# A change to a kernel

A Trainium2 kernel in raw Bass. Each change is traced through the code before it is run; then its result is given, and at the end why.

## The inputs

From the reference program:

~~~python
D_MODEL = 1024
BATCH = 1
SEQ = 512
DEPTH = 2
DEC_BATCH = 8
DEC_SEQ = 16
PAST_LEN = 512
CHUNK = 64
N_META = 16
N_MIXERS = 2
N_GLA = (DEPTH + 1) // 2
N_CONV = DEPTH // 2
GLA_HEADS = 4
GLA_DK = D_MODEL // 2 // GLA_HEADS
GLA_DV = D_MODEL // GLA_HEADS
GLA_HK = GLA_HEADS * GLA_DK
GLA_HV = GLA_HEADS * GLA_DV
GLA_GATE_RANK = 16
GLA_TAU = 16.0
GLA_IN = 2 * GLA_HK + 2 * GLA_HV + GLA_GATE_RANK
CONV_W = 3
D_FF = 2816
EPS = 1e-6
kernel_name = "hybrid_gla_shortconv_convffn_stream_step"
_drawn_inputs = setup_inputs
def setup_inputs(seed: int = 0) -> dict:
    key = jax.random.key(seed)
    ks = jax.random.split(key, 24)
    def nrm(k, shape, scale):
        return jax.random.normal(k, shape, jnp.float32) * scale
    D, F2 = D_MODEL, 2 * D_FF
    return {
        "x_prompt": nrm(ks[0], (BATCH, SEQ, D), 1.0),
        "x_sample": nrm(ks[1], (DEC_BATCH, DEC_SEQ, D), 1.0),
        "state_gla": nrm(ks[2], (N_GLA, DEC_BATCH, GLA_HEADS, GLA_DK, GLA_DV), 1.0),
        "cache_conv": nrm(ks[3], (N_CONV, DEC_BATCH, CONV_W - 1, D), 1.0),
        "cache_ffn": nrm(ks[4], (DEPTH, DEC_BATCH, CONV_W - 1, F2), 1.0),
        "meta": nrm(ks[5], (N_META, D), 1.0),
        "norm_mix": 1.0 + nrm(ks[6], (DEPTH, D), 0.05),
        "norm_ffn": 1.0 + nrm(ks[7], (DEPTH, D), 0.05),
        "norm_final": 1.0 + nrm(ks[8], (D,), 0.05),
        "gla_w_in": nrm(ks[9], (N_GLA, D, GLA_IN), D ** -0.5),
        "gla_w_gate_up": nrm(ks[10], (N_GLA, GLA_GATE_RANK, GLA_HK), GLA_GATE_RANK ** -0.5),
        "gla_b_gate": nrm(ks[11], (N_GLA, GLA_HK), 0.1),
        "gla_head_gain": 1.0 + nrm(ks[12], (N_GLA, GLA_HEADS, GLA_DV), 0.05),
        "gla_w_out": nrm(ks[13], (N_GLA, GLA_HV, D), GLA_HV ** -0.5),
        "sc_w_in": nrm(ks[14], (N_CONV, D, 3 * D), D ** -0.5),
        "sc_conv_w": nrm(ks[15], (N_CONV, CONV_W, D), CONV_W ** -0.5),
        "sc_w_out": nrm(ks[16], (N_CONV, D, D), D ** -0.5),
        "ffn_w_up": nrm(ks[17], (DEPTH, D, F2), D ** -0.5),
        "ffn_conv_w": nrm(ks[18], (DEPTH, CONV_W, F2), CONV_W ** -0.5),
        "ffn_conv_b": nrm(ks[19], (DEPTH, F2), 0.01),
        "ffn_w_down": nrm(ks[20], (DEPTH, D_FF, D), D_FF ** -0.5),
    }
def setup_inputs(seed=0):
    import zlib
    import numpy as np
    out = dict(_drawn_inputs(seed))
    spreads = {}
    factors = {'ffn_conv_b': 5.579}
    for name, (base, spread) in spreads.items():
        noise = np.random.default_rng([zlib.crc32(name.encode()), seed]).standard_normal(out[name].shape)
        drawn = base * np.exp(spread * noise) if base else spread * noise
        out[name] = __import__('jax').numpy.asarray(drawn.astype(out[name].dtype))
    for name, factor in factors.items():
        out[name] = (out[name] * factor).astype(out[name].dtype)
    return out
~~~

## The kernel

This version passes the check below. Parts that the changes do not touch are left out, as marked.

~~~python
import concourse.bass as bass
from concourse import mybir
F32 = mybir.dt.float32
F32R = mybir.dt.float32r
U8 = mybir.dt.uint8
I32 = mybir.dt.int32
ALU = mybir.AluOpType
ACT = mybir.ActivationFunctionType
AX = mybir.AxisListType
P = 128
D = 1024
KT = D // P
PROMPT = 16 + 512
SEQS, SLEN = 8, 16
SAMPLE = SEQS * SLEN
TOK = PROMPT + SAMPLE
HALF = TOK // 2
HP = PROMPT // 2
HEADS, DV = 4, 256
CH = 128
NCH = PROMPT // CH
TAIL = NCH * CH
FF = 2816
FT = FF // P
ZT = 2 * FT
PADDED = 2 + PROMPT + SEQS * (2 + SLEN)
SB = 2 + PROMPT
SW = 2 + SLEN
YN = PADDED - 2
LAST = PROMPT
ZW = LAST + (1 + SEQS) * SW
BANK = 512
RING = 4
TAU = 16.0
LEVELS = [1, 2, 4, 8, 16, 32, 64]
N_UNITS = 2 * HEADS + 16 + 8 + 2 * (ZT + FT) + 24 + 8
GROUPS = FT // 2
TRIPS = (GROUPS - 3) // 2
RING_TURNS = 3
MIX_G = 4
C_NORM, C_BGATE, C_GAIN = 0, 40, 44
C_SCW, C_FFN = 52, 76
C_CCACHE = C_FFN + 2 * ZT * 4
C_EVEN = C_CCACHE + KT * 16
C_ODD, C_EPS, C_HALF_EPS = C_EVEN + 1, C_EVEN + 2, C_EVEN + 3
N_PAR = C_EVEN + 4
EPS = 1e-6
ROOT_ORDER = [("norm", 0)] + [("head_norm", h) for h in range(HEADS)] + [("norm", n) for n in range(1, 5)]
class SlotPlan:
    def __init__(self):
        self.used = [0] * RING
        self.next = 0
        self.steps = {}
    def straight(self, *names):
        for name in names:
            p = self.next % RING
            self.steps[name] = (p, self.used[p], 0)
            self.used[p] += 1
            self.next += 1
    def loop(self, names, trips):
        per = [0] * RING
        where = [(self.next + j) % RING for j in range(len(names))]
        for p in where:
            per[p] += 1
        seen = [0] * RING
        for name, p in zip(names, where):
            self.steps[name] = (p, self.used[p] + seen[p], per[p])
            seen[p] += 1
        for p in range(RING):
            self.used[p] += trips * per[p]
        self.next += len(names)
    def at(self, name, i=0):
        p, base, per = self.steps[name]
        return p, (base + per * i if per else base)
def plan_slots():
# ... lines 76 to 87 left out
        if h:
            s.straight(("head_norm", h - 1))
        if h + 1 < HEADS:
            s.straight(("kT", h + 1))
        s.straight(("o", h, 0), ("o", h, 1))
    s.straight(("head_norm", HEADS - 1))
    s.straight(*[("w_out", m) for m in range(KT)])
    for layer in range(2):
        if layer == 1:
            for g in range(MIX_G):
                for j in range(6):
                    s.straight(("mix", g, j))
                    if g == 0 and j == 1:
                        s.straight(("norm", 2))
                if g:
                    s.straight(*[("mix_out", g - 1, m) for m in range(KT)])
            s.straight(*[("mix_out", MIX_G - 1, m) for m in range(KT)])
        s.straight(("z", layer, 0, 0), ("z", layer, 0, 1), ("norm", 1 + 2 * layer),
                   ("z", layer, 0, 2), ("z", layer, 0, 3))
        s.straight(*[("z", layer, 1, j) for j in range(4)])
        body = []
        for g in range(2):
            body += [("down", layer, g, m) for m in range(KT)] + [("z", layer, 2 + g, j) for j in range(4)]
        s.loop(body, TRIPS)
        s.straight(*[("down", layer, 8, m) for m in range(KT)])
        s.straight(*[("z", layer, 10, j) for j in range(4)])
        s.straight(*[("down", layer, 9, m) for m in range(KT)])
        s.straight(*[("down", layer, 10, m) for m in range(KT)])
    s.straight(("norm", 4))
    return s
def build(nc, x_in, w_in, wgd_in, wgu_in, par_in, reset_in, mask_in, s0_in, zc_in,
# ... lines 119 to 121 left out
    at = [base]
    def sb(name, shape, dt=F32, offset=None, size=None):
        if offset is not None:
            return nc.alloc_sbuf_tensor_at(name, shape, dt, offset=offset)
        n = 4
        for d in shape[1:]:
            n *= d
        t = nc.alloc_sbuf_tensor_at(name, shape, dt, offset=at[0])
        at[0] += (n + 31) // 32 * 32
        return t
# ... lines 132 to 141 left out
    rstd = sb("rstd", [P, TOK])
    ones = sb("ones", [P, P])
# ... lines 144 to 154 left out
    AT = sb("AT", [P, HEADS, TOK])
    spare = at[0]
    osq = sb("osq", [P, 2, TOK])
# ... lines 158 to 166 left out
    sq0 = sb("sq0", [P, KT, TOK], offset=b_at)
# ... lines 168 to 187 left out
    hh = sb("hh", [P, TOK])
# ... lines 189 to 192 left out
    sq = sb("sq", [P, KT, TOK])
    zc = sb("zc", [P, 2 * ZT, 16])
    zl = sb("zl", [P, 2 * ZT, 18])
    cl = sb("cl", [P, KT, 18])
    zp = sb("zp", [P, 4, ZW])
    at[0] = max(at[0], gla_end)
    assert at[0] <= nc.sbuf_top
    ps = nc.alloc_psum_tensor("ps", [P, RING, 2 * BANK], F32)
    names = ["par_in", "gla_in", "wgd_done", "hi_done", "lo_done", "units_used", "consts",
             "xs_hi", "xs_lo", "sq_done", "sum_done", "log_done", "root_done", "soft_done", "mask_in", "d_done", "e_done",
             "lev_done", "r_silu", "dec_done", "chain_stored", "osq_done", "osum_done", "o_done", "x_back",
             "zc_in", "pads_in", "y_done", "zl_saved", "gate_silu", "g_done", "cpads_in", "cy_done",
             "cl_saved", "out_done", "written", "tables_out"]
    sem = {n: nc.alloc_semaphore(n) for n in names}
    filled = [nc.alloc_semaphore(f"filled{i}") for i in range(RING)]
    freed = [nc.alloc_semaphore(f"freed{i}") for i in range(RING)]
    landed = [nc.alloc_semaphore(f"landed{i}") for i in range(RING)]
    x_in_s = [nc.alloc_semaphore(f"x_in{i}") for i in range(KT)]
    snew_stored = [nc.alloc_semaphore(f"snew_stored{i}") for i in range(2)]
    s0_in_s = [nc.alloc_semaphore(f"s0_in{i}") for i in range(2)]
    def two(ap):
        return ap.rearrange("p (h t) -> p h t", h=2)
    def slot(p, n=HALF):
        return ps[:, p, :].rearrange("p (h t) -> p h t", h=2)[:, :, 0:n]
    def blocks(ap, n):
        return ap.rearrange("p (n t) -> p n t", t=n)
    def norm_col(n, m):
        return par[:, C_NORM + 8 * n + m:C_NORM + 8 * n + m + 1]
    block = nc.Block()
    block.__enter__()
    @block.sync
    def _(sp):
        sp.dma_start(raw[:, 0, :, :], w_in[0]).then_inc(landed[0], 16)
        sp.dma_start(par[:, :], par_in).then_inc(sem["par_in"], 16)
        for k in range(KT):
            sp.dma_start(x[:, k, :], x_in[:, k, :]).then_inc(x_in_s[k], 16)
            if k % 2 and k // 2 + 1 < RING:
                sp.dma_start(raw[:, k // 2 + 1, :, :], w_in[k // 2 + 1]).then_inc(landed[k // 2 + 1], 16)
        with sp.Fori(0, N_UNITS // RING - 1) as i:
            for j in range(RING):
                sp.wait_ge(sem["lo_done"], RING * i + j + 1)
                sp.dma_start(raw[:, j, :, :], w_in[bass.ds(RING * i + (RING + j), 1)]
                             .rearrange("u p m n -> p (u m) n")).then_inc(landed[j], 16)
    @block.gpsimd
    def _(pool):
        pool.memset(ones[:, :], 1.0)
        pool.memset(ident[:, :], 0.0)
        pool.drain()
        pool.affine_select(out=ident[:, :], in_=ident[:, :], compare_op=ALU.not_equal, fill=1.0, base=0,
                           pattern=[[-1, P]], channel_multiplier=1).then_inc(sem["consts"], 1)
        def low(j, done):
            pool.wait_ge(sem["hi_done"], done)
            pool.tensor_tensor(wl[:, j, :, :], raw[:, j, :, :], wh[:, j, :, :].bitcast(F32),
                               ALU.subtract).then_inc(sem["lo_done"], 1)
        pool.wait_ge(sem["lo_done"], 1)
        for j in range(1, RING):
            low(j, j + 1)
        with pool.Fori(0, N_UNITS // RING - 1) as i:
            for j in range(RING):
                low(j, RING * i + (RING + j + 1))
    @block.tensor
    def _(pe):
        unit = [0]
        def open_slot(step, i=0):
            p, n = slots.at(step, i)
            if not (isinstance(n, int) and n == 0):
                pe.wait_ge(freed[p], n)
            return p
        def copied(step):
            p, n = slots.at(step)
            pe.wait_ge(freed[p], n + 1)
        def weights(n_ready):
            pe.wait_ge(sem["lo_done"], n_ready)
        def project(step, hi, lo, n_ready, ring, cut, i=0, release=1, before=None):
            p = open_slot(step, i)
            weights(n_ready)
            halves = ((0, 0, cut), (BANK, cut, TOK))
            for k in range(KT):
                if before:
                    before(k)
                for w, v in ((wh, hi), (wh, lo), (wl, hi)):
                    for c, a, z in halves:
                        first = k == 0 and w is wh and v is hi
                        mm = pe.matmul(ps[:, p, c:c + z - a], w[:, ring, k, :], v[:, k, a:z], start=first,
                                       stop=(k == KT - 1 and w is wl))
                        if k == 0 and w is wh and v is hi and c and release:
                            mm.then_inc(sem["units_used"], release)
            mm.then_inc(filled[p], 1)
        def project_down(step, f0, n_ready, rings, i=0, release=1, g_count=None):
            weights(n_ready)
            pe.wait_ge(sem["g_done"], g_count)
            for m in range(KT):
                p = open_slot(step(m), i)
                for f in range(2):
                    for w, v in ((wh, gh), (wh, gl), (wl, gh)):
                        for c, a in ((0, 0), (BANK, HALF)):
                            mm = pe.matmul(ps[:, p, c:c + HALF], w[:, rings[f], m, :], v[:, f0 + f, a:a + HALF],
                                           start=(f == 0 and w is wh and v is gh), stop=(f == 1 and w is wl))
                            if m == 0 and f == 0 and w is wh and v is gh and c:
                                mm.then_inc(sem["units_used"], release)
                mm.then_inc(filled[p], 1)
        def norm_sum(n):
            p = open_slot(("norm", n))
            pe.wait_ge(sem["sum_done"], n + 1)
            src = osq[:, 0, :] if n == 0 else hh
            for c, a in ((0, 0), (BANK, HALF)):
                mm = pe.matmul(ps[:, p, c:c + HALF], ones[:, :], src[:, a:a + HALF], start=True, stop=True)
            mm.then_inc(filled[p], 1)
        n_unit = 0
        def x_ready(n):
            return lambda k: pe.wait_ge(sem["xs_lo"], KT * n + k + 1)
        pe.wait_ge(sem["consts"], 1)
        for h in range(HEADS):
            for j, kind in enumerate("kq"):
                project((kind, h), xh, xl, n_unit + 1, n_unit % RING, HALF, release=1 if n_unit else 0,
                        before=x_ready(0) if n_unit == 0 else None)
                n_unit += 1
            if h == 0:
                norm_sum(0)
                p = open_slot("gate_down")
                pe.wait_ge(sem["wgd_done"], 1)
                for k in range(KT):
                    for v in (xh, xl):
                        for c, a in ((0, 0), (BANK, HALF)):
                            mm = pe.matmul(ps[0:32, p, c:c + HALF], wgd[:, k, :], v[:, k, a:a + HALF],
                                           start=(k == 0 and v is xh), stop=(k == KT - 1 and v is xl))
                mm.then_inc(filled[p], 1)
                copied("gate_down")
                pe.wait_ge(sem["gla_in"], 48)
                for g in range(HEADS):
                    p = open_slot(("gate_up", g))
                    for c, a in ((0, 0), (BANK, HALF)):
                        mm = pe.matmul(ps[:, p, c:c + HALF], wgu[:, g * P:(g + 1) * P], gd[:, a:a + HALF],
                                       start=True, stop=True)
                    mm.then_inc(filled[p], 1)
        def scores(h, lv):
            p = open_slot(("A", h, lv))
# ... lines 330 to 333 left out
            else:
                ks = qs = lev[:, (lv - 1) % 2, :]
                pe.wait_ge(sem["lev_done"], 9 * h + lv)
            for c in range(NCH):
                mm = pe.matmul(ps[:, p, c * CH:(c + 1) * CH], ks[:, c * CH:(c + 1) * CH],
                               qs[:, c * CH:(c + 1) * CH], start=True, stop=True)
            if lv == 0 or LEVELS[lv - 1] < SLEN:
                pe.matmul(ps[:, p, TAIL:PROMPT], ks[:, TAIL:TAIL + P], qs[:, TAIL:PROMPT], start=True, stop=True)
                mm = pe.matmul(ps[:, p, PROMPT:TOK], ks[:, PROMPT:TOK], qs[:, PROMPT:TOK], start=True, stop=True)
            mm.then_inc(filled[p], 1)
        starts = [c * CH for c in range(NCH)] + [TAIL, PROMPT]
        def to_tokens(step, src, release=0):
            p = open_slot(step)
            for t, a in enumerate(starts):
                mm = pe.transpose(ps[:, p, t * P:(t + 1) * P], src[:, a:a + P], ident[:, :])
                if t == 0 and release:
                    mm.then_inc(sem["units_used"], release)
            mm.then_inc(filled[p], 1)
        def value(kind, h, e):
            nonlocal n_unit
            project((kind, h, e), xh, xl, n_unit + 1, n_unit % RING, HALF)
            n_unit += 1
        def transpose_v(h, e):
            copied(("v", h, e))
            to_tokens(("vT", h, e), stage[:, e, :])
# ... lines 359 to 373 left out
        def transpose_k(h):
            pe.wait_ge(sem["lev_done"], 9 * h + 8)
            to_tokens(("kT", h), qk[:, 2 * h, :], release=1 if h == 0 else 0)
        def update(h, j, n, lhsT, rhs):
            p, _ = slots.at(("U", h, j))
            return pe.matmul(ps[:, p, n * DV:(n + 1) * DV], lhsT, rhs, start=True, stop=True,
                             skip_group_check=True), p
        transpose_k(0)
        for h in range(HEADS):
# ... lines 383 to 387 left out
            for c in range(NCH):
                mm, p = update(h, 0, c, kd[:, c, :], v_tok[:, c, vs])
            mm.then_inc(filled[p], 1)
            for j in (1, 2):
                open_slot(("U", h, j))
                for n in range(4):
                    s = 4 * (j - 1) + n
                    rows = slice(32 * (s // 2), 32 * (s // 2) + 32)
                    mm, p = update(h, j, n, kd[rows, 5 + s % 2, :], v_tok[rows, 5, vs])
                mm.then_inc(filled[p], 1)
            open_slot(("U", h, 3))
            mm, p = update(h, 3, 0, kd[0:16, 4, :], v_tok[0:16, 4, vs])
            mm.then_inc(filled[p], 1)
            if h:
                head_norm_step = ("head_norm", h - 1)
                p = open_slot(head_norm_step)
                pe.wait_ge(sem["osum_done"], h)
                for c, a in ((0, 0), (BANK, HALF)):
                    mm = pe.matmul(ps[:, p, c:c + HALF], ones[:, :], osum[:, a:a + HALF], start=True, stop=True)
                mm.then_inc(filled[p], 1)
            if h + 1 < HEADS:
                transpose_k(h + 1)
            copied(("U", h, 0))
            pe.wait_ge(s0_in_s[h % 2], 16 * (h // 2 + 1))
            pe.wait_ge(sem["lev_done"], 9 * h + 9)
            copied(("A", h, 7))
            q = qk[:, 2 * h + 1, :]
            for e in range(2):
# ... lines 416 to 418 left out
                def mm_o(a, z, lhsT, rhs, start, stop):
                    return pe.matmul(ps[:, p, a:z], lhsT, rhs, start=start, stop=stop, skip_group_check=True)
# ... lines 421 to 428 left out
                for s in range(SEQS):
                    a = PROMPT + s * SLEN
                    mm = mm_o(a, a + SLEN, s0[:, h % 2, s, ee], q[:, a:a + SLEN], False, s == SEQS - 1)
                mm.then_inc(filled[p], 1)
        p = open_slot(("head_norm", HEADS - 1))
        pe.wait_ge(sem["osum_done"], HEADS)
        for c, a in ((0, 0), (BANK, HALF)):
            mm = pe.matmul(ps[:, p, c:c + HALF], ones[:, :], osum[:, a:a + HALF], start=True, stop=True)
        mm.then_inc(filled[p], 1)
        for m in range(KT):
            project(("w_out", m), oh, ol, n_unit + 1, n_unit % RING, HALF, release=1 if m else 0,
                    before=(lambda k: k % 2 or pe.wait_ge(sem["o_done"], k // 2 + 1)) if m == 0 else None)
            n_unit += 1
        g_before = 0
        for layer in range(2):
            if layer == 1:
                for g in range(MIX_G):
                    for j in range(6):
                        project(("mix", g, j), xh, xl, n_unit + 1, n_unit % RING, HALF,
                                release=2 if j == 0 and (g != 1) else 1,
                                before=x_ready(2) if g == 0 and j == 0 else None)
                        n_unit += 1
                        if g == 0 and j == 1:
                            norm_sum(2)
                    if g:
                        project_down(lambda m, g=g: ("mix_out", g - 1, m), 2 * ((g - 1) % 2), n_unit + 2,
                                     [n_unit % RING, (n_unit + 1) % RING], g_count=g_before + 2 * g)
                        n_unit += 2
                project_down(lambda m: ("mix_out", MIX_G - 1, m), 2 * ((MIX_G - 1) % 2), n_unit + 2,
                             [n_unit % RING, (n_unit + 1) % RING], release=2, g_count=g_before + 2 * MIX_G)
                n_unit += 2
                g_before += 2 * MIX_G
            def z_units(g, i=0, release=1, norm=None):
                nonlocal n_unit
                for j in range(4):
                    u = n_unit + j
                    project(("z", layer, g, j), xh, xl, 12 * i + (u + 1), u % RING, HP, i=i,
                            release=release if j == 0 else 1,
                            before=x_ready(norm) if norm is not None and j == 0 else None)
                    if norm is not None and j == 1:
                        norm_sum(norm)
                n_unit += 4
            def down_units(g, count, i=0, release=1):
                nonlocal n_unit
                u = n_unit
                project_down(lambda m: ("down", layer, g, m), 2 * (g % 2), 12 * i + (u + 2),
                             [u % RING, (u + 1) % RING], i=i, release=release, g_count=count)
                n_unit += 2
            z_units(0, release=2 if layer else 1, norm=1 + 2 * layer)
            z_units(1)
            with nc.Fori(0, TRIPS, engines=[mybir.EngineType.PE], hint_back_edge=True) as i:
                for g in range(2):
# ... lines 481 to 489 left out
        assert n_unit == N_UNITS
    @block.vector
    def _(dve):
        def take(step, i=0):
            p, n = slots.at(step, i)
            dve.wait_ge(filled[p], n + 1)
            return p
        def split_low(n, m):
            dve.wait_ge(sem["xs_hi"], KT * min(n, 3) + m + 1)
            dve.scalar_tensor_tensor(out=xl[:, m, :], in0=x[:, m, :], scalar=norm_col(n, m),
                                     in1=xh[:, m, :].bitcast(F32), op0=ALU.mult,
                                     op1=ALU.subtract).then_inc(sem["xs_lo"], 1)
        def sum_squares(n):
            dve.wait_ge(sem["sq_done"], KT * (n + 1))
            src, out = (sq0, osq[:, 0, :]) if n == 0 else (sq, hh[:, :])
            dve.tensor_reduce(out, src[:, :, :].rearrange("p k t -> p t k"), AX.X,
                              ALU.add).then_inc(sem["sum_done"], 1)
        def inverse_root(n_root, step, r, v, d):
            p = take(step)
            dve.wait_ge(sem["log_done"], n_root + 1)
            dve.tensor_scalar(two(v), slot(p), -0.5 / d, par[:, C_HALF_EPS:C_HALF_EPS + 1], ALU.mult,
                              ALU.add).then_inc(freed[p], 1)
            dve.wait_ge(sem["root_done"], n_root + 1)
            dve.drain()
            dve.tensor_tensor(v, v, r, ALU.mult)
            dve.drain()
            dve.tensor_tensor(v, v, r, ALU.mult)
            dve.drain()
            dve.scalar_tensor_tensor(out=r, in0=v, scalar=1.5, in1=r, op0=ALU.add, op1=ALU.mult)
            dve.drain()
        def invert_std(n):
            inverse_root(ROOT_ORDER.index(("norm", n)), ("norm", n), rstd[:, :], osq[:, 1, :] if n == 0 else cg[:, :], D)
        def update_x(steps, n):
            for m in range(KT):
                p = take(steps(m))
                dve.tensor_tensor(two(x[:, m, :]), slot(p), two(x[:, m, :]), ALU.add).then_inc(freed[p], 1)
                if m and n < 4:
                    split_low(n, m - 1)
            if n < 4:
                split_low(n, KT - 1)
            sum_squares(n)
        dve.wait_ge(sem["hi_done"], 1)
        dve.tensor_tensor(wl[:, 0, :, :], raw[:, 0, :, :], wh[:, 0, :, :].bitcast(F32),
                          ALU.subtract).then_inc(sem["lo_done"], 1)
        dve.wait_ge(sem["par_in"], 16)
        for m in range(KT):
            split_low(0, m)
        sum_squares(0)
        dve.wait_ge(sem["gla_in"], 48)
        dve.tensor_copy(wgd[:, :, 0:16], wgd_raw[:, :, :])
        dve.drain()
        dve.tensor_tensor(wgd[:, :, 16:32], wgd_raw[:, :, :], wgd[:, :, 0:16].bitcast(F32),
                          ALU.subtract).then_inc(sem["wgd_done"], 1)
        invert_std(0)
        def take_kq(h):
            p = take(("k", h))
            dve.tensor_tensor(two(qk[:, 2 * h, :]), slot(p), two(rstd[:, :]), ALU.mult).then_inc(freed[p], 1)
            p = take(("q", h))
            dve.scalar_tensor_tensor(out=two(qk[:, 2 * h + 1, :]), in0=slot(p), scalar=float(P) ** -0.5,
                                     in1=two(rstd[:, :]), op0=ALU.mult, op1=ALU.mult).then_inc(freed[p], 1)
        take_kq(0)
        p = take("gate_down")
        dve.tensor_tensor(two(gd[:, :]), slot(p)[0:32], two(rstd[0:32, :]), ALU.mult).then_inc(freed[p], 1)
        for h in range(HEADS):
            p = take(("gate_up", h))
            dve.tensor_scalar(two(pre[:, h, :]), slot(p), par[:, C_BGATE + h:C_BGATE + h + 1], None,
                              ALU.add).then_inc(freed[p], 1)
        take_kq(1)
        dve.wait_ge(sem["soft_done"], 1)
# ... lines 559 to 566 left out
        def width(t):
            return TOK if LEVELS[t] < SLEN else TAIL
# ... lines 569 to 594 left out
        def keep(h, lv):
            p = take(("A", h, lv))
            w = TOK if lv == 0 else width(lv - 1)
            dve.copy_predicated(AT[:, h, 0:w], mask[:, lv, 0:w], ps[:, p, 0:w]).then_inc(freed[p], 1)
        def take_value(kind, h, e):
            if kind == "v" and h:
                dve.wait_ge(sem["r_silu"], 2 * (h - 1) + e + 1)
            if kind == "r":
                take(("vT", h, e))
            p = take((kind, h, e))
            dve.tensor_tensor(two(stage[:, e, :]), slot(p), two(rstd[:, :]), ALU.mult).then_inc(freed[p], 1)
        for h in range(HEADS):
            dve.memset(AT[:, h, :], 0.0)
# ... lines 608 to 625 left out
        def finish(h):
            inverse_root(ROOT_ORDER.index(("head_norm", h)), ("head_norm", h), osq[:, 0, :], osq[:, 1, :], DV)
            dve.tensor_tensor(o32[:, :, :], o32[:, :, :],
                              osq[:, 0:1, :].to_broadcast([P, 2, TOK]), ALU.mult)
            dve.drain()
            dve.tensor_copy(oh[:, 2 * h:2 * h + 2, :], o32[:, :, :])
            dve.drain()
            dve.tensor_tensor(ol[:, 2 * h:2 * h + 2, :], o32[:, :, :],
                              oh[:, 2 * h:2 * h + 2, :].bitcast(F32), ALU.subtract).then_inc(sem["o_done"], 1)
        for h in range(HEADS):
# ... lines 636 to 641 left out
            for c in range(1, NCH):
# ... lines 643 to 645 left out
                if c == NCH - 1:
                    ins.then_inc(freed[p], 1)
                dve.drain()
            dve.wait_ge(s0_in_s[h % 2], 16 * (h // 2 + 1))
# ... lines 650 to 665 left out
            for e in range(2):
# ... lines 667 to 670 left out
                dve.scalar_tensor_tensor(out=o32[:, e, :], in0=ps[:, p, 0:TOK],
                                         scalar=par[:, C_GAIN + 2 * h + e:C_GAIN + 2 * h + e + 1],
                                         in1=sr[:, 2 * h + e, :], op0=ALU.mult,
                                         op1=ALU.mult).then_inc(freed[p], 1)
            dve.tensor_tensor(osum[:, :], osq[:, 0, :], osq[:, 1, :], ALU.add).then_inc(sem["osum_done"], 1)
        dve.memset(zp[:, :, 0:2], 0.0)
        finish(HEADS - 1)
        dve.wait_ge(sem["x_back"], 16)
        update_x(lambda m: ("w_out", m), 1)
        def convolve(src, out, w_col, bias):
            dve.tensor_scalar(out, src[:, 0:YN], w_col(0), w_col(3) if bias else None, ALU.mult,
                              ALU.add if bias else ALU.bypass)
            for j in (1, 2):
                dve.drain()
                last = dve.scalar_tensor_tensor(out=out, in0=src[:, j:j + YN], scalar=w_col(j), in1=out,
                                                op0=ALU.mult, op1=ALU.add)
            return last
        def gate_hidden(gate, f):
            up = y[:, 1, :]
            dve.tensor_tensor(hh[:, 0:PROMPT], gate[0][:, 0:PROMPT], up[:, 0:PROMPT], ALU.mult)
            dve.tensor_tensor(blocks(hh[:, PROMPT:TOK], SLEN), gate[1],
                              blocks(up[:, SB:PADDED], SW)[:, :, 0:SLEN], ALU.mult)
            dve.drain()
            dve.tensor_copy(gh[:, f, :], hh[:, :])
            dve.drain()
            dve.tensor_tensor(gl[:, f, :], hh[:, :], gh[:, f, :].bitcast(F32),
                              ALU.subtract).then_inc(sem["g_done"], 1)
        def take_padded(p, zi, factor, cut):
            if cut == HP:
                dve.tensor_tensor(zp[:, zi, 2:SB].rearrange("p (h t) -> p h t", h=2), slot(p, HP),
                                  factor[:, 0:PROMPT].rearrange("p (h t) -> p h t", h=2), ALU.mult)
            else:
                dve.tensor_tensor(zp[:, zi, 2:2 + cut], ps[:, p, 0:cut], factor[:, 0:cut], ALU.mult)
                dve.tensor_tensor(zp[:, zi, 2 + cut:SB], ps[:, p, BANK:BANK + PROMPT - cut],
                                  factor[:, cut:PROMPT], ALU.mult)
            a = BANK + PROMPT - cut
            dve.tensor_tensor(blocks(zp[:, zi, SB:PADDED], SW)[:, :, 2:SW], blocks(ps[:, p, a:a + SAMPLE], SLEN),
                              blocks(factor[:, PROMPT:TOK], SLEN), ALU.mult).then_inc(freed[p], 1)
        def z_unit(step, layer, z, j, i=0):
            zz = z + layer * ZT
            p = take(step, i)
            if not (isinstance(z, int) and zz < 4):
                dve.wait_ge(sem["zl_saved"], zz - 3)
            take_padded(p, j, rstd, HP)
            dve.drain()
            dve.wait_ge(sem["pads_in"], zz + 1)
            def col(c):
                return par[:, bass.ds(zz * 4 + (C_FFN + c), 1)]
            convolve(zp[:, j, :], y[:, j % 2, 0:YN], col, True).then_inc(sem["y_done"], 1)
        def group(layer, g, z0, i=0, f_count=None, late=True):
            for j in range(4):
                z_unit(("z", layer, g, j), layer, z0 + j, j, i)
                if j == 1 or j == 3 and not late:
                    gate_z(g, j, f_count)
        def gate_z(g, j, f_count):
            dve.drain()
            dve.wait_ge(sem["gate_silu"], f_count + (j + 1) // 2)
            gate_hidden((sg[:, :], blocks(sg[:, SB:PADDED], SW)[:, :, 0:SLEN]), 2 * (g % 2) + j // 2)
        def down(layer, g, i=0, late=None):
            for m in range(KT):
                if m == 2 and late:
                    late()
                p = take(("down", layer, g, m), i)
                dve.tensor_tensor(two(x[:, m, :]), slot(p), two(x[:, m, :]), ALU.add).then_inc(freed[p], 1)
            dve.drain()
        def gate_mix(E):
            dve.drain()
            gate_hidden((bg[:, E % 2, :], blocks(bg[:, E % 2, PROMPT:TOK], SLEN)), E % 4)
        def mixer():
            dve.wait_ge(sem["zl_saved"], ZT)
            for g in range(MIX_G + 1):
                if g < MIX_G:
                    for e in range(2):
                        E = 2 * g + e
                        dve.drain()
                        p = take(("mix", g, 3 * e))
                        dve.tensor_tensor(two(bg[:, e, :]), slot(p), two(rstd[:, :]),
                                          ALU.mult).then_inc(freed[p], 1)
                        p = take(("mix", g, 3 * e + 1))
                        dve.tensor_tensor(two(cg[:, :]), slot(p), two(rstd[:, :]), ALU.mult).then_inc(freed[p], 1)
                        dve.drain()
                        dve.tensor_tensor(cg[:, :], cg[:, :], rstd[:, :], ALU.mult)
                        dve.drain()
                        p = take(("mix", g, 3 * e + 2))
                        if E >= 2:
                            dve.wait_ge(sem["cl_saved"], E - 1)
                        take_padded(p, e, cg, HALF)
                        dve.drain()
# ... lines 759 to 764 left out
                if 1 <= g < MIX_G:
                    for m in range(KT):
                        if m == 2:
                            gate_mix(2 * g + 1)
                        p = take(("mix_out", g - 1, m))
                        dve.tensor_tensor(two(x[:, m, :]), slot(p), two(x[:, m, :]), ALU.add).then_inc(freed[p], 1)
                    dve.drain()
            update_x(lambda m: ("mix_out", MIX_G - 1, m), 3)
        for layer in range(2):
            n = 1 + 2 * layer
            if layer == 1:
                mixer()
                dve.wait_ge(sem["cl_saved"], KT)
            f0 = layer * FT
            invert_std(n)
            group(layer, 0, 0, f_count=f0, late=False)
            group(layer, 1, 4, f_count=f0 + 2)
            with dve.Fori(0, TRIPS) as i:
                for g in range(2):
                    count = 4 * i + (f0 + 2 + 2 * g)
                    down(layer, g, i, lambda: gate_z(1 + g, 3, count))
                    group(layer, 2 + g, 8 * i + (8 + 4 * g), i, count + 2)
            down(layer, 8, late=lambda: gate_z(9, 3, f0 + 18))
            group(layer, 10, 40, f_count=f0 + 20)
            down(layer, 9, late=lambda: gate_z(10, 3, f0 + 20))
            update_x(lambda m: ("down", layer, 10, m), n + 1)
            if layer == 0:
                invert_std(2)
        invert_std(4)
        for m in range(KT):
            dve.scalar_tensor_tensor(out=x[:, m, :], in0=x[:, m, :], scalar=norm_col(4, m), in1=rstd[:, :],
                                     op0=ALU.mult, op1=ALU.mult).then_inc(sem["out_done"], 1)
    @block.scalar
    def _(act):
        def take(step, i=0):
            p, n = slots.at(step, i)
            act.wait_ge(filled[p], n + 1)
            return p
        def copied(step):
            p, n = slots.at(step)
            act.wait_ge(freed[p], n + 1)
        def split_high(n, m):
            act.activation(xh[:, m, :], x[:, m, :], ACT.Copy, scale=norm_col(n, m)).then_inc(sem["xs_hi"], 1)
        def square(n, m):
            act.activation((sq0 if n == 0 else sq)[:, m, :], x[:, m, :], ACT.Square).then_inc(sem["sq_done"], 1)
        def root(step, r, d):
            act.activation(tiny[:, :], ones[:, 0:1], ACT.Ln)
            p = take(step)
            act.activation(two(r), slot(p), ACT.Ln, scale=1.0 / d,
                           bias=par[:, C_EPS:C_EPS + 1]).then_inc(sem["log_done"], 1)
            act.drain()
            act.activation(r, r, ACT.Exp, scale=-0.5).then_inc(sem["root_done"], 1)
        def norm_root(n):
            root(("norm", n), rstd[:, :], D)
        def head_root(h):
            root(("head_norm", h), osq[:, 0, :], DV)
        def norm_inputs(steps, n, u=None):
            for m in range(KT):
                copied(steps(m))
                if n < 4:
                    split_high(n, m)
                square(n, m)
                if u is not None:
                    high(u + m)
        def high(u, i=0):
            if isinstance(u, int) and u >= N_UNITS:
                return
            j = u % RING
            act.wait_ge(landed[j], 16 * RING_TURNS * i + 16 * (u // RING + 1))
            if u >= RING:
                act.wait_ge(sem["units_used"], RING * RING_TURNS * i + (u - RING + 1))
            act.activation(wh[:, j, :, :], raw[:, j, :, :], ACT.Copy).then_inc(sem["hi_done"], 1)
        high(0)
        act.wait_ge(sem["consts"], 1)
        act.dma_start(wgd_raw[:, :, :], wgd_in).then_inc(sem["gla_in"], 16)
# ... lines 840 to 864 left out
        def decay(h, t):
# ... lines 866 to 869 left out
            if t < 7:
                act.activation(e, e, ACT.Abs)
                act.drain()
                act.activation(e, e, ACT.Exp, scale=-1.0 / TAU).then_inc(sem["e_done"], 1)
            elif t == 7:
                act.activation(e, e, ACT.Exp, scale=1.0 / TAU).then_inc(sem["e_done"], 1)
            else:
                act.wait_ge(sem["lev_done"], 9 * h + 7)
                act.activation(e, b[:, h, :], ACT.Exp, scale=1.0 / TAU).then_inc(sem["e_done"], 1)
        def v_to_tokens(h, e):
            p = take(("vT", h, e))
            c = (2 * h + e) * P
            act.copy(v_tok[:, :, c:c + P], blocks(ps[:, p, 0:6 * P], P)).then_inc(freed[p], 1)
        def gate_r(h, e):
            copied(("r", h, e))
            act.activation(sr[:, 2 * h + e, :], stage[:, e, :], ACT.Silu).then_inc(sem["r_silu"], 1)
        for h in range(HEADS):
# ... lines 887 to 906 left out
            act.activation(dec[:, h, 4:13], blocks(b[:, h, TAIL:TOK], SLEN)[:, :, SLEN - 1], ACT.Exp,
                           scale=1.0 / TAU).then_inc(sem["dec_done"], 1)
        def load_states(h):
            act.dma_start(s0[:, h % 2, :, :], s0_in[:, h, :, :]).then_inc(s0_in_s[h % 2], 16)
        def k_to_tokens(h):
            p = take(("kT", h))
            act.copy(kd[:, 0:5, :], blocks(ps[:, p, 0:5 * P], P))
            for odd in range(2):
                last = act.activation(kd[:, 5 + odd, :], ps[:, p, 5 * P:6 * P], ACT.Copy,
                                      scale=par[:, C_EVEN + odd:C_EVEN + odd + 1])
            last.then_inc(freed[p], 1)
# ... lines 918 to 926 left out
        for h in range(HEADS):
# ... lines 928 to 934 left out
            for e in range(2):
                p = take(("o", h, e))
                if e == 0 and h:
                    act.wait_ge(sem["o_done"], h)
                act.activation(osq[:, e, :], ps[:, p, 0:TOK], ACT.Square).then_inc(sem["osq_done"], 1)
            if h + 2 < HEADS:
                load_states(h + 2)
# ... lines 942 to 947 left out
        unit = 2 * HEADS + 16 + RING
        norm_inputs(lambda m: ("w_out", m), 1, unit)
        unit += KT
        def pads(z, j, layer):
            zz = z + layer * ZT
            act.copy(blocks(zp[:, j, SB:PADDED], SW)[:, :, 0:2],
                     zc[:, bass.ds(zz, 1), :].rearrange("p z (s w) -> p (z s) w", w=2)
                     ).then_inc(sem["pads_in"], 1)
        def z_unit(z, j, layer, more=True):
            zz = z + layer * ZT
            act.wait_ge(sem["y_done"], zz + 1)
            act.copy(zl[:, bass.ds(zz, 1), :].rearrange("p z (s w) -> p (z s) w", w=2),
                     blocks(zp[:, j, LAST:ZW], SW)[:, :, 0:2]).then_inc(sem["zl_saved"], 1)
        def gate(f_count):
            act.wait_ge(sem["g_done"], f_count[1])
            act.activation(sg[:, 0:YN], y[:, 0, 0:YN], ACT.Silu).then_inc(sem["gate_silu"], 1)
        act.wait_ge(sem["zc_in"], 16)
        g_before = 0
        for layer in range(2):
            if layer == 1:
                norm_inputs(lambda m: ("down", 0, GROUPS - 1, m), 2)
                high(unit)
                high(unit + 1)
                unit += 2
                for e in range(2):
                    act.copy(blocks(zp[:, e, SB:PADDED], SW)[:, :, 0:2],
                             par[:, C_CCACHE + 16 * e:C_CCACHE + 16 * e + 16].rearrange("p (s w) -> p s w", w=2)
                             ).then_inc(sem["cpads_in"], 1)
                high(unit)
                norm_root(2)
                act.dma_start(zl_out[:, 0:ZT, :], zl[:, 0:ZT, :]).then_inc(sem["tables_out"], 16)
                for g in range(MIX_G):
                    for e in range(2):
                        E = 2 * g + e
                        if E:
                            high(unit)
                        high(unit + 1)
                        act.wait_ge(sem["cy_done"], E + 1)
                        act.copy(cl[:, E, :].rearrange("p (s w) -> p s w", w=2),
                                 blocks(zp[:, E % 2, LAST:ZW], SW)[:, :, 0:2]).then_inc(sem["cl_saved"], 1)
                        if E + 2 < KT:
                            c = C_CCACHE + 16 * (E + 2)
                            act.copy(blocks(zp[:, E % 2, SB:PADDED], SW)[:, :, 0:2],
                                     par[:, c:c + 16].rearrange("p (s w) -> p s w", w=2)
                                     ).then_inc(sem["cpads_in"], 1)
                        high(unit + 2)
                        unit += 3
                    if g:
                        high(unit)
                        high(unit + 1)
                        unit += 2
                act.drain()
                act.dma_start(cl_out, cl[:, :, :]).then_inc(sem["tables_out"], 16)
                g_before += KT
                norm_inputs(lambda m: ("mix_out", MIX_G - 1, m), 3)
# ... lines 1003 to 1007 left out
            def z_group(z0, f, more, i=0):
                nonlocal unit
                for j in range(4):
                    z_unit(z0 + j, j, layer)
                    if j % 2 == 0:
                        gate((None, f + j // 2))
                    if more:
                        pads(z0 + j + 4, j, layer)
                    high(unit, i)
                    unit += 1
            def down_units(i=0):
                nonlocal unit
                high(unit, i)
                high(unit + 1, i)
                unit += 2
# ... lines 1023 to 1039 left out
            down_units()
            z_group(ZT - 4, g_before + FT - 2, False)
            down_units()
            act.drain()
            g_before += FT
        norm_inputs(lambda m: ("down", 1, GROUPS - 1, m), 4)
        act.dma_start(zl_out[:, ZT:, :], zl[:, ZT:, :]).then_inc(sem["tables_out"], 16)
        norm_root(4)
        act.wait_ge(sem["tables_out"], 48)
    @block.sync
    def _(sp):
        for m in range(KT):
            sp.wait_ge(sem["out_done"], m + 1)
            sp.dma_start(y_out[:, m, :], x[:, m, :]).then_inc(sem["written"], 16)
        sp.wait_ge(sem["written"], 16 * KT)
    block.__exit__(None, None, None)
def _units(w, cols):
    return [w[:, c:c + P].reshape(KT, P, P).transpose(1, 0, 2) for c in cols]
def _down_units(w, f):
    return [w[P * t:P * (t + 1), :].reshape(P, KT, P) for t in f]
def _weights(gla_w_in, gla_w_out, sc_w_in, sc_w_out, up, down):
    import numpy as np
    units = []
    for h in range(HEADS):
        units += _units(gla_w_in, [512 + P * h, P * h])
# ... lines 1065 to 1067 left out
    def ffn(layer):
        def z(g):
            return _units(up[layer], [P * f + FF * half for f in (2 * g, 2 * g + 1) for half in range(2)])
        def d(g):
            return _down_units(down[layer], (2 * g, 2 * g + 1))
        out = z(0) + z(1)
        for g in range(2, GROUPS):
            out += d(g - 2) + z(g)
        return out + d(GROUPS - 2) + d(GROUPS - 1)
    def mix_z(g):
        return _units(sc_w_in, [P * e + D * part for e in (2 * g, 2 * g + 1) for part in range(3)])
# ... lines 1079 to 1084 left out
def _tiles(a):
    return a.T.reshape(-1, P, a.shape[0]).transpose(1, 0, 2)
def _masks():
    import numpy as np
    out = np.zeros((P, 8, TOK), np.uint8)
    for start, n in [(c * CH, CH) for c in range(NCH)] + [(TAIL, 16), (PROMPT, SAMPLE)]:
        s, t = np.arange(n)[:, None], np.arange(n)[None, :]
        out[:n, 0, start:start + n] = s == t
        for lv, m in enumerate(LEVELS):
            if m < SLEN or n == CH and start < TAIL:
                out[:n, lv + 1, start:start + n] = (s // (2 * m) == t // (2 * m)) & (s % (2 * m) < m) & (t % (2 * m) >= m)
    return out.reshape(P, -1).view(np.int32)
def kernel(**inputs):
# ... lines 1098 to 1122 left out
    ins = {
        "x_t": _tiles(tokens), "w_units": _weights(a["gla_w_in"][0], a["gla_w_out"][0], a["sc_w_in"][0],
                                                   a["sc_w_out"][0], a["ffn_w_up"], a["ffn_w_down"]),
        "w_gate_down": wgd, "w_gate_up": wgu, "params": par, "scan_reset": reset, "level_masks": _masks(),
        "states": a["state_gla"][0].transpose(2, 1, 0, 3), "ffn_cache": zc,
    }
# ... lines 1129 to 1132 left out
    for name, v in ins.items():
        arrays[name] = np.ascontiguousarray(v)
        args.append(nc.dram_tensor(name, v.shape, mb.dt.from_np(v.dtype), kind="ExternalInput").ap())
    for name, shape in outs.items():
        args.append(nc.dram_tensor(name, shape, mb.dt.float32, kind="ExternalOutput").ap())
# ... lines 1138 to 1149 left out
~~~

## The check

Each version is built for the chip and then run in the instruction-level simulator with its race detector on. The run must end, and the outputs must be finite and agree with the reference within bounds. A version can fail by a data race, a semaphore race, a deadlock, NaN or inf, wrong values, a read of memory that it has not written, or a refusal by the build. The simulator fills memory that was never written with NaN and refuses most reads of bytes that still belong to an earlier tile.

## Change 1, to the kernel above

~~~diff
--- before.py
+++ after.py
@@ -37,6 +37,7 @@
 GROUPS = FT // 2
 TRIPS = (GROUPS - 3) // 2
 RING_TURNS = 3
+POOL_OUT = 3
 MIX_G = 4
 C_NORM, C_BGATE, C_GAIN = 0, 40, 44
 C_SCW, C_FFN = 52, 76
@@ -97,13 +98,12 @@
             for g in range(MIX_G):
                 for j in range(6):
                     s.straight(("mix", g, j))
-                    if g == 0 and j == 1:
+                    if g == 0 and j == 0:
                         s.straight(("norm", 2))
                 if g:
                     s.straight(*[("mix_out", g - 1, m) for m in range(KT)])
             s.straight(*[("mix_out", MIX_G - 1, m) for m in range(KT)])
-        s.straight(("z", layer, 0, 0), ("z", layer, 0, 1), ("norm", 1 + 2 * layer),
-                   ("z", layer, 0, 2), ("z", layer, 0, 3))
+        s.straight(("z", layer, 0, 0), ("norm", 1 + 2 * layer), *[("z", layer, 0, j) for j in range(1, 4)])
         s.straight(*[("z", layer, 1, j) for j in range(4)])
         body = []
         for g in range(2):
@@ -202,7 +202,7 @@
              "xs_hi", "xs_lo", "sq_done", "sum_done", "log_done", "root_done", "soft_done", "mask_in", "d_done", "e_done",
              "lev_done", "r_silu", "dec_done", "chain_stored", "osq_done", "osum_done", "o_done", "x_back",
              "zc_in", "pads_in", "y_done", "zl_saved", "gate_silu", "g_done", "cpads_in", "cy_done",
-             "cl_saved", "out_done", "written", "tables_out"]
+             "cl_saved", "out_done", "pool_out", "gained", "final_std", "written", "tables_out"]
     sem = {n: nc.alloc_semaphore(n) for n in names}
     filled = [nc.alloc_semaphore(f"filled{i}") for i in range(RING)]
     freed = [nc.alloc_semaphore(f"freed{i}") for i in range(RING)]
@@ -250,6 +250,10 @@
         with pool.Fori(0, N_UNITS // RING - 1) as i:
             for j in range(RING):
                 low(j, RING * i + (RING + j + 1))
+        pool.wait_ge(sem["gained"], POOL_OUT)
+        pool.wait_ge(sem["final_std"], 1)
+        for m in range(KT - POOL_OUT, KT):
+            pool.tensor_tensor(x[:, m, :], x[:, m, :], rstd[:, :], ALU.mult).then_inc(sem["pool_out"], 1)
     @block.tensor
     def _(pe):
         unit = [0]
@@ -294,9 +298,9 @@
         def norm_sum(n):
             p = open_slot(("norm", n))
             pe.wait_ge(sem["sum_done"], n + 1)
-            src = osq[:, 0, :] if n == 0 else hh
+            src = sq0 if n == 0 else sq
             for c, a in ((0, 0), (BANK, HALF)):
-                mm = pe.matmul(ps[:, p, c:c + HALF], ones[:, :], src[:, a:a + HALF], start=True, stop=True)
+                mm = pe.matmul(ps[:, p, c:c + HALF], ones[:, :], src[:, 0, a:a + HALF], start=True, stop=True)
             mm.then_inc(filled[p], 1)
         n_unit = 0
         def x_ready(n):
@@ -448,7 +452,7 @@
                                 release=2 if j == 0 and (g != 1) else 1,
                                 before=x_ready(2) if g == 0 and j == 0 else None)
                         n_unit += 1
-                        if g == 0 and j == 1:
+                        if g == 0 and j == 0:
                             norm_sum(2)
                     if g:
                         project_down(lambda m, g=g: ("mix_out", g - 1, m), 2 * ((g - 1) % 2), n_unit + 2,
@@ -465,7 +469,7 @@
                     project(("z", layer, g, j), xh, xl, 12 * i + (u + 1), u % RING, HP, i=i,
                             release=release if j == 0 else 1,
                             before=x_ready(norm) if norm is not None and j == 0 else None)
-                    if norm is not None and j == 1:
+                    if norm is not None and j == 0:
                         norm_sum(norm)
                 n_unit += 4
             def down_units(g, count, i=0, release=1):
@@ -499,11 +503,16 @@
             dve.scalar_tensor_tensor(out=xl[:, m, :], in0=x[:, m, :], scalar=norm_col(n, m),
                                      in1=xh[:, m, :].bitcast(F32), op0=ALU.mult,
                                      op1=ALU.subtract).then_inc(sem["xs_lo"], 1)
-        def sum_squares(n):
-            dve.wait_ge(sem["sq_done"], KT * (n + 1))
-            src, out = (sq0, osq[:, 0, :]) if n == 0 else (sq, hh[:, :])
-            dve.tensor_reduce(out, src[:, :, :].rearrange("p k t -> p t k"), AX.X,
-                              ALU.add).then_inc(sem["sum_done"], 1)
+        def add_square(n, m):
+            if m == 0:
+                return
+            dve.wait_ge(sem["sq_done"], KT * n + m + 1)
+            if m > 1:
+                dve.drain()
+            total, src = (sq0 if n == 0 else sq)[:, 0, :], (sq0 if n == 0 else sq)[:, m, :]
+            ins = dve.tensor_tensor(total, total, src, ALU.add)
+            if m == KT - 1:
+                ins.then_inc(sem["sum_done"], 1)
         def inverse_root(n_root, step, r, v, d):
             p = take(step)
             dve.wait_ge(sem["log_done"], n_root + 1)
@@ -523,18 +532,21 @@
             for m in range(KT):
                 p = take(steps(m))
                 dve.tensor_tensor(two(x[:, m, :]), slot(p), two(x[:, m, :]), ALU.add).then_inc(freed[p], 1)
-                if m and n < 4:
-                    split_low(n, m - 1)
+                if m:
+                    if n < 4:
+                        split_low(n, m - 1)
+                    add_square(n, m - 1)
             if n < 4:
                 split_low(n, KT - 1)
-            sum_squares(n)
+            add_square(n, KT - 1)
         dve.wait_ge(sem["hi_done"], 1)
         dve.tensor_tensor(wl[:, 0, :, :], raw[:, 0, :, :], wh[:, 0, :, :].bitcast(F32),
                           ALU.subtract).then_inc(sem["lo_done"], 1)
         dve.wait_ge(sem["par_in"], 16)
         for m in range(KT):
             split_low(0, m)
-        sum_squares(0)
+        for m in range(KT):
+            add_square(0, m)
         dve.wait_ge(sem["gla_in"], 48)
         dve.tensor_copy(wgd[:, :, 0:16], wgd_raw[:, :, :])
         dve.drain()
@@ -791,7 +803,8 @@
             if layer == 0:
                 invert_std(2)
         invert_std(4)
-        for m in range(KT):
+        dve.drain().then_inc(sem["final_std"], 1)
+        for m in range(KT - POOL_OUT):
             dve.scalar_tensor_tensor(out=x[:, m, :], in0=x[:, m, :], scalar=norm_col(4, m), in1=rstd[:, :],
                                      op0=ALU.mult, op1=ALU.mult).then_inc(sem["out_done"], 1)
     @block.scalar
@@ -824,6 +837,9 @@
                 if n < 4:
                     split_high(n, m)
                 square(n, m)
+                if n == 4 and m >= KT - POOL_OUT:
+                    act.drain()
+                    act.activation(x[:, m, :], x[:, m, :], ACT.Copy, scale=norm_col(4, m)).then_inc(sem["gained"], 1)
                 if u is not None:
                     high(u + m)
         def high(u, i=0):
@@ -974,6 +990,7 @@
                              par[:, C_CCACHE + 16 * e:C_CCACHE + 16 * e + 16].rearrange("p (s w) -> p s w", w=2)
                              ).then_inc(sem["cpads_in"], 1)
                 high(unit)
+                high(unit + 1)
                 norm_root(2)
                 act.dma_start(zl_out[:, 0:ZT, :], zl[:, 0:ZT, :]).then_inc(sem["tables_out"], 16)
                 for g in range(MIX_G):
@@ -981,7 +998,7 @@
                         E = 2 * g + e
                         if E:
                             high(unit)
-                        high(unit + 1)
+                            high(unit + 1)
                         act.wait_ge(sem["cy_done"], E + 1)
                         act.copy(cl[:, E, :].rearrange("p (s w) -> p s w", w=2),
                                  blocks(zp[:, E % 2, LAST:ZW], SW)[:, :, 0:2]).then_inc(sem["cl_saved"], 1)
@@ -1049,7 +1066,10 @@
     @block.sync
     def _(sp):
         for m in range(KT):
-            sp.wait_ge(sem["out_done"], m + 1)
+            if m < KT - POOL_OUT:
+                sp.wait_ge(sem["out_done"], m + 1)
+            else:
+                sp.wait_ge(sem["pool_out"], m - (KT - POOL_OUT) + 1)
             sp.dma_start(y_out[:, m, :], x[:, m, :]).then_inc(sem["written"], 16)
         sp.wait_ge(sem["written"], 16 * KT)
     block.__exit__(None, None, None)
~~~

### Trace

1. The diff, in its order.
   - `POOL_OUT = 3` is new.
   - `plan_slots` moves `("norm", 2)` behind `("mix", 0, 0)`, and norm 1 and norm 3 behind `("z", layer, 0, 0)`. This touches the PSUM ring and `filled`/`freed`.
   - New semaphores: `pool_out`, `gained`, `final_std`.
   - The Pool queue gains a tail multiplying `x[:, 5..7, :]` by `rstd`.
   - `norm_sum` reads `sq0[:, 0]` or `sq[:, 0]` instead of `osq[:, 0]` or `hh`.
   - The PE calls `norm_sum` after `j == 0` in the mixer and in `z_units`.
   - `sum_squares` becomes `add_square`, a running in-place sum.
   - DVE gains a drain with an increment, and its output loop shrinks to m = 0..4.
   - ACT scales `x[:, 5..7]` by the gain in place for n = 4.
   - ACT's second `high` in the first mixer trip moves before `norm_root(2)`.
   - SP waits on `pool_out` for m = 5..7.

2. Does the slot plan match the issue order? Plan: `mix 0 0`, `norm 2`, `mix 0 1`, ...; PE: `if g == 0 and j == 0: norm_sum(2)`. For FFN, the plan gives z00, norm, z01..z03, and `z_units` has `norm is not None and j == 0`. DVE takes the norm first (`invert_std`), then z00. Each step's count comes from the same `slots.at`, and consecutive users of a slot are four steps apart. Both orders agree.

3. Can the earlier `norm_sum` block the PE for ever? It waits for `sum_done >= n + 1`. For n = 1, DVE needs eight squares, the last being `square(1, 7)`, issued after ACT's `high(34)`. That needs `units_used >= 31`. `w_out` units are 24..31, and the start of unit 31 brings the count to 31. The PE reaches that before z00, so square 7 is made.
   For n = 2, `norm_inputs` has no `u`, so no `high` lies between squares. For n = 3 the two highs before `norm_inputs` are units 130 and 131, needing 127 and 128. `project_down` of the last `mix_out` releases 2 at its start, giving 128. None of these needs z01 or `mix 0 1`.

4. Does the moved `high(unit + 1)` close a cycle? At the end of layer 0 the PE has used units 32..97, and the mixer starts at 98. ACT runs four ahead: its first two highs are 100 and 101, then `high(102)` and the moved `high(103)`. `high(103)` needs `units_used >= 103 - 4 + 1 = 100`.
   - Unit 98 (`release=2`) brings it to 98, unit 99 to 99, and unit 100 (`mix 0 2`) to 100.
   - Unit 100 needs `lo_done >= 101`, supplied through `high(100)`, which is earlier on ACT.
   - Its slot is the fourth of the run mix00, norm, mix01, mix02. These four slots last held down-10 tiles m = 4..7, all freed in `update_x`.

   So unit 100 starts without `rstd`, `high(103)` passes, and `norm_root(2)` follows. Unit 101 needs mix00's slot back, hence `rstd`, but nothing before `norm_root` waits on unit 101. In later trips `if E:` does both highs, so each unit is still converted once. No cycle.

5. ACT lines 1023 to 1039 are left out, and they hold the FFN `norm_root`. Could norms 1 or 3 hang there? The norm's matmuls now come earlier, and z01 and z02 still precede any slot that needs `rstd`: z03 is again the first reuse of z00's slot. A high there that needs z01 or z02 to start is still met. The unseen lines are not guessed at beyond this.

6. The running sum. m = 0 returns. m = 1 waits `sq_done >= KT * n + 2` and adds tile 1 into tile 0, both ACT-written. m = 2 to 7 do `dve.drain()` first, then add. The Trainium skill (VectorE) warns that the automatic per-op flush does not make a same-engine read-after-write safe; here an explicit `dve.drain()` separates each write of `total` from its next read. The last add carries `sum_done`, with all earlier adds drained. Counts: n = 4, m = 7 waits for 40, and ACT makes 8 squares for each of 5 norms. The n = 0 square calls lie in omitted lines; by their `sq_done` use they also total eight, but their order is not printed. The sum equals the old reduction up to rounding.

7. In `update_x`, does `add_square(n, m - 1)` deadlock against ACT? At m = 3 DVE has freed tile 3, then waits for square 2. ACT makes it after `copied(steps(2))`, already freed. Final `add_square(n, 7)` waits for square 7 after tile 7 is freed. It closes.

8. Does the PE's later read of the sum race? For `sq`: the next writer is ACT `square(n + 1, m)`, far behind `take(("norm", n))` in `root`, which waits on `filled` from the norm matmul. The Trainium skill says matmuls complete in program order, so that increment covers both halves. DVE's next write comes later still. `sq` is allocated without an offset after `hh`, and the printed `zc`, `zl`, `cl`, `zp` follow it.

9. `sq0` is the sharper case: it lies at `b_at`, so its bytes are reused. DVE's writes before `take(("norm", 0))` are the `wgd` copies; the rest (`osq[:, 1, :]`, `qk`, `gd`, `pre`) follow that take, hence follow the PE read. ACT's writes after root 0 also follow it. The allocations at `b_at` and ACT's lines 840 to 864 are left out, so a DMA into that region ordered only by `sum_done` cannot be excluded, and none is printed. The squares had to live there until DVE finished anyway, so early loads cannot share the bytes.
   The operand `src[:, 0, a:a+HALF]` is 328 fp32 columns, below 512, in SBUF: legal.

10. The output tail, m = 5, 6, 7. ACT waits `copied(("down", 1, 10, m))`, so DVE's add has landed. `square` reads `x[:, m]`, `act.drain()` completes it, then the Copy with `norm_col(4, m)` rewrites it and increments `gained` to 1, 2, 3. DVE does not read these tiles afterwards: for n = 4 `split_low` is skipped and the final loop stops at m = 4.

11. Pool: its weight loop ends after 48 trips of four (196 units), then it waits `gained >= 3` and `final_std >= 1`. The increment sits on `dve.drain()` after `invert_std(4)`; the PSUM page names a drain as a sound place for such an increment. ACT's writes of `rstd` precede DVE's through `root_done`. Pool operands are SBUF fp32, legal for it, and each core works on its own partitions. DVE meanwhile only reads `rstd` and writes other tiles.
   The product (x·gain)·rstd is the same value. SP waits `pool_out` 1, 2, 3 and `out_done` 1..5; each semaphore has one incrementing engine. All eight DMAs count into `written`, 128 in all.

12. Semaphores: 40 named plus 12 for the ring, 8 for x and 4 for states make 64, below the 256 on the core, of which some are reserved. No SBUF is added.

13. Weighing: no fault was met. The riskiest new access is the PE's read of `sq0[:, 0, :]` over reusable bytes. For DVE and ACT the take of `("norm", 0)` closes it; hidden loads remain the main doubt. The second is the moved `high(103)`, closed by unit 100's start. A pass is forecast.

Verdict before the run: it passes the check (chance of passing: 87 in 100).

### Result

The version passed the check.

## Why change 1 passed

A near version failed with a data race:

~~~text
RaceCondition: Single-core race (core 0)
WRITE(hh_91) without proper synchronization with prior op READ(oh_85) which is PE instruction #1801, but this WRITE is only synchronized with PE instructions through #1782.
Prior Instruction I-2236 :  PE Matmult out=[dt.float32@ps_set+1024:[[4096, 128], [1, 328]]] in=[dt.float32r@oh_85_set+1968:[[5248, 128], [1, 328]], dt.float32r@wh_53_set+3456:[[4096, 128], [1, 128]]] start_tensor_calc=False stop_tensor_calc=False tile_size=(128, 128) tile_position=(0, 0) 
[cut]
~~~

From that version to this one:

~~~diff
--- before.py
+++ after.py
@@ -299,7 +299,7 @@
             p = open_slot(("norm", n))
             pe.wait_ge(sem["sum_done"], n + 1)
-            src = osq[:, 0, :] if n == 0 else hh
+            src = sq0 if n == 0 else sq
             for c, a in ((0, 0), (BANK, HALF)):
-                mm = pe.matmul(ps[:, p, c:c + HALF], ones[:, :], src[:, a:a + HALF], start=True, stop=True)
+                mm = pe.matmul(ps[:, p, c:c + HALF], ones[:, :], src[:, 0, a:a + HALF], start=True, stop=True)
             mm.then_inc(filled[p], 1)
         n_unit = 0
@@ -505,5 +505,4 @@
                                      op1=ALU.subtract).then_inc(sem["xs_lo"], 1)
         def add_square(n, m):
-            total, src = (osq[:, 0, :], sq0) if n == 0 else (hh[:, :], sq)
             if m == 0:
                 return
@@ -511,5 +510,6 @@
             if m > 1:
                 dve.drain()
-            ins = dve.tensor_tensor(total, src[:, 0, :] if m == 1 else total, src[:, m, :], ALU.add)
+            total, src = (sq0 if n == 0 else sq)[:, 0, :], (sq0 if n == 0 else sq)[:, m, :]
+            ins = dve.tensor_tensor(total, total, src, ALU.add)
             if m == KT - 1:
                 ins.then_inc(sem["sum_done"], 1)
~~~

The easiest place to break was the running sum's address. `update_x` now calls `add_square(n, m - 1)` inside its loop, so for n = 1 the first add runs at m = 2, while the PE may still be on later `w_out` tiles.

The near version put the total in `hh[:, :]`. The message pairs WRITE(hh_91) with PE READ(oh_85), so the two share bytes; the offsets are not printed. `oh_85_set+1968` is 3 × 656, so k = 3; `wh_53_set+3456` is ring 3, k = 3; `ps_set+1024` is slot 1. With ordering only through #1782, #1801 lies 19 on: 18 matmuls for k = 0..2, then the first of k = 3. That fits `w_out` tile 3, with DVE having taken only tile 2 (likely; the message names no DVE step).

Before the change, `sum_squares` waited for all eight squares, each behind `copied(steps(m))`, so every read of `oh` was over.

Here `total` is `sq[:, 0, :]`, bytes that ACT's `square(1, 0)` already writes after tile 0, as in the passing kernel. DVE adds there only after `sq_done`, so no new address is written early. `norm_sum` reads the same tile behind `sum_done`. The deciding rule comes from the message: a write needs an order after earlier reads of the same bytes.

On a chip. No chip run of this version is shown, and a pass in the simulator leaves that open.

The trace in hindsight. The forecast was right. Steps 6 and 7 carried the add's order and progress, steps 3 and 4 the moved `norm_sum` and `high`. Step 8 examined `sq` only against its next writer. It never asked whether PE's `w_out` reads still held the total's bytes, the risk the near run exposes, so the central reason is missing.

Step 11 is false in "its weight loop ends after 48 trips of four (196 units)": 48 × 4 = 192, and the first four units are converted before the loop. The wait is unaffected.

Steps 5, 6 and 9 leaned on left-out lines: the FFN `norm_root`, the n = 0 squares and the buffers at `b_at`. The pass settles those doubts for the simulator only.

To carry over. When a reduction done after a loop becomes a running sum inside it, check who still reads the accumulator's bytes at the first add, aliased buffers included. Accumulating into a tile already written at that point adds no earlier write to a new address.
